# A change to a kernel

A Trainium2 kernel in raw Bass. Each change is traced through the code before it is run; then its result is given, and at the end why.

## The inputs

From the reference program:

~~~python
D_MODEL = 1024
BATCH = 1
SEQ = 256
DEPTH = 2
GRID_W = 64
CTX_LEN = 256
HEAD_DIM = 64
ROPE_THETA = 10000.0
Q_BLOCK = 128
EPS = 1e-6
B_WIDTH = D_MODEL // 4
B_GROUPS = 4
B_GROUP_DIM = B_WIDTH // B_GROUPS
POOL_WINDOWS = (2, 4, 8, 16)
A_WIDTH = D_MODEL - B_WIDTH
A_Q_HEADS = A_WIDTH // HEAD_DIM
A_KV_HEADS = A_Q_HEADS // 3
A_GROUP = A_Q_HEADS // A_KV_HEADS
A_KV_WIDTH = A_KV_HEADS * HEAD_DIM
A_IN_WIDTH = A_WIDTH + 2 * A_KV_WIDTH + B_WIDTH
D_CH = D_MODEL // 4
C_QK_DIM = HEAD_DIM
C_V_DIM = 2 * HEAD_DIM
C_WIDTH = D_MODEL - D_CH
C_HEADS = C_WIDTH // C_V_DIM
CONV_WIDTH = 31
C_IN_WIDTH = 3 * C_WIDTH + 2 * D_CH
FFN_HIDDEN = -(-8 * D_MODEL // (3 * 256)) * 256
ALPHA = (2.0 * DEPTH) ** 0.25
BETA = (8.0 * DEPTH) ** -0.25
F32 = jnp.float32
N_MEM = 256
N_MIXERS = 2
D_MIX = D_MODEL
ML_HEADS = 4
ML_HEAD_DIM = 192
ML_WIDTH = ML_HEADS * ML_HEAD_DIM
ML_CHUNK = 64
RG_WIDTH = 768
RG_BLOCKS = 8
RG_BLOCK_DIM = RG_WIDTH // RG_BLOCKS
RG_CONV = 4
RG_C = 8.0
def setup_inputs(seed=0):
    out = dict(first_inputs(seed))
    for name, value in second_inputs(seed + 1).items():
        if name != "x":
            out[name + "_2"] = value
    return out
def setup_inputs(seed=0):
    import zlib
    import numpy as np
    out = dict(_drawn_inputs(seed))
    spreads = {}
    factors = {'ab_q_gain': 8.0,
     'ab_k_gain': 8.0,
     'ab_pool_scale': 8.0,
     'cd_lambda_q1': 4.581,
     'cd_lambda_k1': 8.0,
     'cd_lambda_q2': 8.0,
     'cd_lambda_k2': 8.0,
     'cd_subln_gain': 8.0,
     'cd_conv_b': 8.0,
     'cd_conv_ln_g': 8.0,
     'cd_conv_ln_b': 8.0,
     'ada_b': 4.349,
     'mlstm_norm_g_2': 8.0,
     'rglru_conv_b_2': 7.358,
     'rglru_b_a_2': 22.698,
     'rglru_b_x_2': 8.0,
     'ln1_b_2': 3.363,
     'peer_w_q_2': 7.512,
     'peer_subkeys_2': 7.503,
     'peer_u_2': 8.0,
     'peer_v_2': 7.542,
     'ln2_b_2': 3.558}
    for name, (base, spread) in spreads.items():
        noise = np.random.default_rng([zlib.crc32(name.encode()), seed]).standard_normal(out[name].shape)
        drawn = base * np.exp(spread * noise) if base else spread * noise
        out[name] = __import__('jax').numpy.asarray(drawn.astype(out[name].dtype))
    for name, factor in factors.items():
        out[name] = (out[name] * factor).astype(out[name].dtype)
    return out
~~~

## The kernel

This version passes the check below. Parts that the changes do not touch are left out, as marked.

~~~python
import math
from contextlib import ExitStack
import numpy as np
import concourse.bass as bass
from concourse import mybir
ALU = mybir.AluOpType
ACT = mybir.ActivationFunctionType
F32 = mybir.dt.float32
F32R = mybir.dt.float32r
BF16 = mybir.dt.bfloat16
U32 = mybir.dt.uint32
AX_X = mybir.AxisListType.X
P = 128
D = 1024
T = 256
KD = D // P
DEPTH = 2
HD = 64
FFN = 2816
FH = FFN // P
# ... lines 21 to 33 left out
PH = 8
KEYS = 128
# ... lines 36 to 38 left out
R = 6
SPLIT = 3
QUARTER = D // 4
PHASES = 3
CTX, LAT = 0, 1
Q_ORDER = [0, 3, 1, 4, 2, 5, 6, 9, 7, 10, 8, 11]
def const_layout():
    at, off = {}, 0
# ... lines 47 to 49 left out
        at[name] = (off, off + n)
# ... lines 51 to 53 left out
    at, off = {}, 0
# ... lines 55 to 61 left out
        at[name] = (off, off + n)
        off += n
    return at, off
def stage_list():
    s = [("lambda", "va")]
    for l in range(2):
        s += [("ada0", "pav")] if l == 0 else []
        s += [("modulate0", "av")] if l == 0 else []
# ... lines 70 to 77 stand in the diff
        s += [(f"attend{l}", "pav"), (f"out{l}{LAT}", "pavg")]
    return s
# ... lines 80 to 99 left out
ROPE = {0: [(j, T) for j in range(8)], 1: [(j, 0) for j in range(6)] + [(j, T) for j in range(6, 12)]}
def project_tiles(l):
    return [(first + m, t0, nt, form) for first, n, t0, nt, form, _ in PROJECT[l] for m in range(n)]
QUERIES = 2 * PH
# ... lines 104 to 112 stand in the diff
        blocks.append((f"project{l}", tensor, 1, n))
        for _ in range(ADA_AFTER[l][n]):
# ... lines 115 to 133 left out
    return weight_blocks(tensor) + (QUERIES if tensor.startswith("peer") else 0)
def weight_blocks(tensor):
    return TILES[tensor.rstrip("01")]
def first_block(stage):
    total = 0
    for name, tensor, n, *_ in WEIGHTS:
        if name == stage:
            return total
        total += blocks_of(tensor, n)
    raise KeyError(stage)
# ... lines 144 to 149 left out
def after_output(stage, t, unit):
    return t * (unit + 1) + (first_block(stage) + 3 * unit + 1)
def split_before(stage):
    total = 0
    for name, tensor, n, *_ in WEIGHTS:
        if name == stage:
# ... lines 156 to 162 stand in the diff
        self.eng, self.sem, self.n = eng, sem, 0
    def __call__(self, ins):
# ... lines 165 to 169 left out
        self.at = 0
    def steps(self, eng, n, unit, step, phases=2):
        per = math.lcm(R // math.gcd(R, unit), phases)
        if self.at == 0 and n > per:
            self.steps(eng, per, unit, step, phases)
            self.steps(eng, n - per, unit, lambda i, par, b: step(i + per, par, b), phases)
            return
        turns = n // per
        if turns < 2:
            turns = 0
        base = self.at
        def blocks(k, it):
            out = []
            for b in range(unit):
                s = base + k * unit + b
                out.append((s % R, s // R + it * (per * unit // R), s + it * (per * unit), s % SPLIT))
            return out
        if turns:
            with eng.Fori(0, turns) as it:
                for k in range(per):
                    step(it * per + k, k % phases, blocks(k, it))
        for i in range(turns * per, n):
            step(i, i % phases, blocks(i, 0))
        self.at += n * unit
def program(nc, a, out, spread_rows):
    ctx = ExitStack()
    with ctx:
        def sb(name, shape, dt=F32):
            return ctx.enter_context(nc.sbuf_tensor(name, shape, dt))
        def sem(name):
            return ctx.enter_context(nc.semaphore(name))
        C_AT, C_N = const_layout()
        Q_AT, Q_N = param_layout()
        ring = sb("ring", [P, R, D])
# ... lines 204 to 217 left out
        x_split = sb("x_split", [P, 2, KD, T], F32R)
        h_split = sb("h_split", [P, PHASES, 2, T], F32R)
        ps = ctx.enter_context(nc.psum_tensor("ps", [P, 8, 512], F32))
# ... lines 221 to 223 left out
        def const(name, rows=P, lo_row=0):
            lo, hi = C_AT[name]
            return consts[lo_row:lo_row + rows, lo:hi]
        def param(name, i=0, rows=P, n=1):
            lo = Q_AT[name][0] + i
# ... lines 229 to 293 left out
        block_used = sem("block_used")
# ... lines 295 to 307 left out
        w_high, w_low = sem("weights_high"), sem("weights_low")
# ... lines 309 to 331 left out
        coef_made, coef_high, coef_ready, gelu_made = (sem(n) for n in (
# ... lines 333 to 342 left out
        def rg_sum(g):
            bank = (0, 1, 2, 3, 6, 7, 0, 1)[g // 2]
            return ps[0:RB, bank, (g % 2) * T:(g % 2 + 1) * T]
        def enter(eng, name):
            for e in "pavg":
                n = stages_of(e, name)
                if n:
                    eng.wait_ge(stage[e], n)
# ... lines 351 to 386 left out
        def out_tiles(l, n):
            lo = n * T if l == 0 else 0
            if l < 3:
                return [(mixed[:, k, lo:lo + T], P) for k in range(KD)]
            return [(mixed[:, k, 0:T], P) for k in (8, 9)] + [(mixed[0:RB, k, 0:T], RB) for k in range(NRB)]
# ... lines 392 to 399 left out
        def _(sp):
# ... lines 401 to 404 left out
            def fetch(t, i, blk):
                slot, _, seq, _ = blk
                src = t[i, :, :] if isinstance(i, int) else t[bass.ds(i, 1), :, :].rearrange("o p n -> (o p) n")
                if not isinstance(seq, int) or seq >= R:
                    sp.wait_ge(block_used, seq - (R - 1))
                sp.dma_start(ring[0:t.shape[1], slot, 0:t.shape[2]], src).then_inc(filled[slot], 16)
# ... lines 411 to 424 left out
            def stream_peer(l):
# ... lines 426 to 433 left out
                def routed_rows(j):
                    if j % READ == 4 and j // READ + 1 < -(-KEYS // READ):
                        sp.wait_ge(coef_made, KEYS * l + j - 4 + 1)
# ... lines 437 to 457 left out
        def _(pool):
# ... lines 459 to 527 left out
            for e in "pav":
                pool.wait_ge(stage[e], stages_of(e, f"out3{LAT}") + 1)
            pool.dma_start(out, x[:, LAT, :, :]).then_inc(stored, 16)
            pool.wait_ge(stored, 16)
        @block.tensor
        def _(pe):
            place = RingPlace()
            n_out = [0, 0]
            n_unit, n_ln, n_hid, n_mean, n_back, n_split, n_tile = [0], [0], [0], [0], [0], [0], [0]
            mm = nc.tensor.matmul
            def leave():
                pe.drain().then_inc(stage["p"], 1)
            def wait_filled(blk):
                slot, turn, _, _ = blk
                pe.wait_ge(filled[slot], (turn + 1) * 16)
            def ada_block(l, n, k, blk):
# ... lines 544 to 548 left out
                last.then_inc(block_used, 1)
# ... lines 550 to 556 left out
            def ada(l):
# ... lines 558 to 569 left out
                def one(n, par, b):
                    for k in range(KD):
# ... lines 572 to 575 left out
                        last.then_inc(block_used, 1)
# ... lines 577 to 583 left out
            def project(src, runs, fresh=False):
                for run, (_, n, t0, nt, form, width) in enumerate(runs):
                    def one(m, par, b):
# ... lines 587 to 605 left out
                        last.then_inc(block_used, 1)
# ... lines 607 to 619 left out
            def project_early(l):
                if l == 0:
                    enter(pe, "project0")
                tiles = project_tiles(l)
                out0, rope0 = len(project_tiles(0)) * l, len(ROPE[0]) * l
                def product(n, b):
                    _, t0, nt, form = tiles[n]
                    wait_filled(b)
                    if n >= 2:
                        pe.wait_ge(early_out, out0 + n - 1)
# ... lines 630 to 641 left out
                    last.then_inc(block_used, 1)
# ... lines 643 to 648 left out
                def partner(i):
# ... lines 650 to 652 left out
                    else:
                        pe.wait_ge(early_out, out0 + GLU + i + 1)
# ... lines 655 to 746 left out
            def passes(dst, w, at, rhs, first, final, shared=False):
                for i, (wp, rp) in enumerate(((0, 0), (0, 1), (1, 0))):
# ... lines 749 to 756 stand in the diff
                    if i == 0:
                        wait_filled(b[0])
                    else:
                        pe.wait_ge(w_low, base + i)
# ... lines 761 to 775 stand in the diff
                              start=(k == 0), stop=(k == KD - 1))
                last.then_inc(ln_var, 1)
                n_ln[0] += 1
            def token_rows(ph, b, first, final):
                for r in range(2):
                    for c in range(2):
                        for i, (hp, wp) in enumerate(((0, 0), (0, 1), (1, 0))):
                            last = mm(ps[:, 2 * r + c, :], h_split[:, ph, hp, r * P:(r + 1) * P],
                                      w_split[:, b[3], wp, c * 512:(c + 1) * 512],
                                      start=(first and i == 0), stop=(final and i == 2),
                                      skip_group_check=True)
                        if final and (r, c) != (1, 1):
                            last.then_inc(bank_ready, 1)
# ... lines 789 to 795 stand in the diff
                        split_ready(k)
                        for j, b in enumerate(blks):
                            if k == 0:
                                pe.wait_ge(w_low, b[2] + (w_base + 1))
                            last = passes(ps[:, 4, j * T:(j + 1) * T], b[3], k * P, [x_split[:, i, k, :] for i in range(2)],
                                          k == 0 and j == 0, k == KD - 1, shared=True)
                            if k == KD - 1:
                                last.then_inc(block_used, 1)
                    n_split[0] += 1
                def go_in(t, ph, blks):
                    if not isinstance(t, int) or t >= PHASES:
                        pe.wait_ge(hid_ready, t + (base - 2))
                    for j, b in enumerate(blks):
                        pe.wait_ge(w_low, b[2] + (w_base + 1))
                        for k in range(KD):
                            last = passes(ps[:, 4 + ph, j * T:(j + 1) * T], b[3], k * P,
                                          [x_split[:, i, k, :] for i in range(2)], k == 0, k == KD - 1)
                        last.then_inc(block_used, 1)
                def go_out(t, ph, b, first=False, final=False):
                    pe.wait_ge(hid_ready, t + (base + 1))
                    pe.wait_ge(w_low, b[2] + (w_base + 1))
# ... lines 817 to 820 left out
                place.steps(pe, 1, unit, lambda _, ph, b: go_in_first(b))
                place.steps(pe, 1, unit, lambda _, ph, b: go_in(1, 1, b))
                place.steps(pe, 1, unit + 1, lambda i, ph, b: both(0, 0, b, first=True))
                place.steps(pe, n - 3, unit + 1, lambda i, ph, b: both(i + 1, (ph + 1) % PHASES, b), PHASES)
                for t in (n - 2, n - 1):
# ... lines 826 to 833 stand in the diff
                    for r in range(2):
                        last = nc.tensor.transpose(wide[:, m, r * P:(r + 1) * P], by_token[:, r, m * P:(m + 1) * P],
# ... lines 836 to 923 left out
            def peer(l):
                name = f"hidden{l}"
                pe.wait_ge(subk_loaded, 16 * (l - 1))
                lb = l - 2
                base, first, w_base = 2 * PH * lb, first_block(name), split_before(name)
                def query(m, b):
# ... lines 930 to 935 left out
                    last.then_inc(block_used, 1)
                def score(m):
                    pe.wait_ge(q_kept, base + m + 1)
                    if m >= 4:
                        pe.wait_ge(k_best, PH * lb + m // 2 - 1)
# ... lines 941 to 944 left out
                def go_in(u, bank, blk, split):
                    if not isinstance(u, int) or u >= 2:
                        pe.wait_ge(gelu_made, u + (KEYS * lb - 1))
                    pe.wait_ge(w_low, split)
                    for k in range(KD):
# ... lines 950 to 958 stand in the diff
                    for half in range(2):
                        bank = 2 * (s % 2) + half
                        if s >= 2:
                            pe.wait_ge(g_kept, 2 * U_SPREAD * lb + 2 * (s - 2) + half + 1)
# ... lines 963 to 967 left out
                def turn_picks():
                    pe.wait_ge(k_pick, l - 1)
                    for t in range(2):
                        for i in range(3):
                            last = mm(single[:, t, i * P:(i + 1) * P], picks[:, i, t, :], const("ident"),
# ... lines 973 to 998 stand in the diff
                        turn_picks()
                    if 0 <= u - (QUERIES + U_PICK) < U_SPREAD:
                        spread(u - (QUERIES + U_PICK))
                    early_input(u)
# ... lines 1003 to 1009 stand in the diff
                place.steps(pe, 1, 1, lambda _, par, b: go_out(KEYS - 1, (KEYS - 1) % PHASES, b[0], final=True))
                turn_back(by_token_at[False])
                norm(name)
                leave()
            ada(0)
            for l in range(2):
                project_early(l)
                attend(l)
                if l == 0:
# ... lines 1019 to 1027 stand in the diff
                    project(x[:, LAT, :, :], PROJECT[2])
                else:
                    project(x[:, LAT, :, :], PROJECT[3][0:2], fresh=True)
                    rglru_gates(True)
                    project(x[:, LAT, :, :], PROJECT[3][2:3])
# ... lines 1033 to 1063 left out
        def _(act):
# ... lines 1065 to 1067 left out
            def leave():
                act.drain().then_inc(stage["a"], 1)
            def project(name, runs, at, done):
                done += first_block(name)
                for first, n, _, nt, _, width in runs:
                    def one(i):
                        for par in range(2):
                            act.wait_ge(block_used, 2 * i + (done + par + 1))
                            lo = at + (first + par) * 512
# ... lines 1077 to 1122 left out
            def project_early(l):
                enter(act, f"project{l}")
                for n, (j, _, nt, _) in enumerate(project_tiles(l)):
                    act.wait_ge(block_used, product_block(l, n) + 1)
# ... lines 1127 to 1156 left out
            def keep_ada(l, n, done):
                act.wait_ge(block_used, done)
# ... lines 1159 to 1161 left out
            def heads_squares(name, tiles):
                enter(act, name)
                for i in range(len(tiles) + 1):
                    if i < len(tiles):
# ... lines 1166 to 1168 left out
                        f(work[:, (i % 2) * 512:(i % 2) * 512 + n], tiles[i], ACT.Square).then_inc(squared, 1)
# ... lines 1170 to 1177 left out
            def attend(l):
# ... lines 1179 to 1217 left out
                heads(n - 1)
                n_unit[0] += n
                leave()
            def shifted(s, ln, k12, k):
                f(x[:, s, k, :], res[:, k, :], ACT.Identity, bias=param(f"ln{ln}b{k12}", k)).then_inc(ln_x, 1)
            def norm(name, s, ln, k12, follow=None, prepare=None):
                if prepare:
                    prepare()
                for q in range(4):
                    act.wait_ge(ln_centred, 4 * n_ln[0] + q + 1)
                    f(work[:, q * 2 * T:(q + 1) * 2 * T].rearrange("p (k t) -> p k t", k=2), res[:, 2 * q:2 * q + 2, :],
                      ACT.Square).then_inc(ln_squared, 1)
                act.wait_ge(ln_var, n_ln[0] + 1)
                root(work[:, 4096:4096 + T], pair[:, 1, 0:T], 0 if ln < 2 else 1)
                for k in range(KD):
                    act.wait_ge(ln_scaled, KD * n_ln[0] + k + 1)
                    if follow != "shift":
                        shifted(s, ln, k12, k)
                    if follow == "shift":
                        f(x_split[:, 0, k, :], h2[:, k, :], ACT.Identity, bias=cols[:, 104 + k:105 + k]).then_inc(x_high, 1)
                    elif follow == "split":
                        f(x_split[:, 0, k, :], res[:, k, :], ACT.Identity, bias=param(f"ln{ln}b{k12}", k)).then_inc(x_high, 1)
                n_ln[0] += 1
            def high_of(b, lag, rows=P):
                slot, turn, seq, w = b
                act.wait_ge(filled[slot], (turn + 1) * 16)
                act.wait_ge(block_used, seq - lag)
                f(w_split[0:rows, w, 0, :], ring[0:rows, slot, :], ACT.Copy).then_inc(w_high, 1)
            def out_highs(name, tiles):
                place.at = first_block(name) + 1
                for i in range(1, len(tiles)):
                    tile, rows = tiles[i]
                    place.steps(act, 1, 1, lambda _, par, b: high_of(b[0], SPLIT - 1, rows))
                    f(h_split[0:rows, i % PHASES, 0, :], tile, ACT.Copy).then_inc(tile_high, 1)
            def first_highs(name):
                place.at = first_block(name)
# ... lines 1254 to 1259 stand in the diff
                base = n_hid[0]
                def high(b):
                    high_of(b, SPLIT - 1)
                def later(lo, hi):
                    for k in range(lo, hi):
                        act.wait_ge(ln_later, KD * n_later[0] + k + 1)
                        shifted(s, l, 1, k)
                    if (l, s) == (0, LAT):
                        modulate(1, lo, hi)
                    n_later[0] += hi == KD
                def one(t, ph):
                    act.wait_ge(block_used, after_input(name, t, unit))
                    if not isinstance(t, int) or t >= PHASES:
                        act.wait_ge(hid_ready, t + (base - 2))
                    f(gate[:, ph, :], ps[:, 4 + ph, T:2 * T], ACT.Silu).then_inc(gate_ready, 1)
                hidden_steps(act, place, name, n, unit, high, one, later)
# ... lines 1276 to 1282 stand in the diff
                        act.wait_ge(bank_ready, 3 * n_back[0] + i + 1)
                    else:
                        act.wait_ge(block_used, first_block(name) + blocks_in(name))
                    f(by_token[:, i // 2, (i % 2) * 512:(i % 2 + 1) * 512], ps[:, i, :], ACT.Copy).then_inc(rows_kept, 1)
                n_back[0] += 1
            def peer(l):
                name = f"hidden{l}"
                lb = l - 2
                first, w_base = first_block(name), split_before(name)
                high = high_of
                def gelu(u, at, bank, used):
                    act.wait_ge(block_used, used)
                    if not isinstance(u, int) or u >= AHEAD:
                        act.wait_ge(coef_made, u + (KEYS * lb + 1 - AHEAD))
                    dst = early[:, at, :] if isinstance(at, int) else \
                        early[:, bass.ds(at, 1), :].rearrange("p o t -> p (o t)")
                    f(dst, ps[:, 4 + bank, 0:T], ACT.Gelu).then_inc(gelu_made, 1)
                def early_gelu(u):
                    gelu(u, u, u % 2, first + (2 * u + 2 if u < QUERIES else u + QUERIES + 1))
                def spread_kept(s):
                    for half in range(2):
                        n = 2 * U_SPREAD * lb + 2 * s + half
                        act.wait_ge(g_ready, n + 1)
                        if s % 2 == 0 and half == 0 and s >= 4:
                            act.wait_ge(g_stored[s // 2 % 2], 16 * (T // WRITE // 2 * lb + s // 4))
# ... lines 1308 to 1310 left out
                    if s % 2:
                        act.wait_ge(g_kept, 2 * U_SPREAD * lb + 2 * s + 2)
                        act.dma_start(spread_rows[lb][:, s // 2, :, :], staged[:, s // 2 % 2, :, :])\
                            .then_inc(g_stored[s // 2 % 2], 16)
                for m in range(QUERIES):
                    act.wait_ge(block_used, first + 2 * m + 1)
                    if m >= 4:
                        act.wait_ge(k_score, 2 * PH * lb + m - 3)
# ... lines 1319 to 1321 left out
                for u in range(QUERIES, AHEAD - 2):
# ... lines 1323 to 1328 left out
                    if u == QUERIES + U_PICK - 2:
                        for t in range(2):
                            act.wait_ge(k_turn, 2 * lb + t + 1)
# ... lines 1332 to 1356 left out
            for l in range(2):
# ... lines 1358 to 1362 left out
                if l == 0:
                    enter(act, "modulate0")
                    modulate(0)
                    leave()
                project_early(l)
                attend(l)
# ... lines 1369 to 1375 stand in the diff
            for l in (2, 3):
                enter(act, f"project{l}")
# ... lines 1378 to 1386 left out
                if l == 2:
# ... lines 1388 to 1407 left out
                    leave()
# ... lines 1409 to 1415 stand in the diff
            chain = Chain(dve, chain_v)
            place = RingPlace()
            n_unit, n_ln, n_follow, n_hid, n_sq, n_root, n_back, n_tile = [0], [0], [0], [0], [0], [0], [0], [0]
            v = nc.vector
            def leave():
                dve.drain().then_inc(stage["v"], 1)
# ... lines 1422 to 1444 left out
            def project_early(l):
# ... lines 1446 to 1465 left out
                else:
                    conv_taps(2 * len(ROPE[1]), CONV)
                    dve.wait_ge(conv_p, 1)
                    v.tensor_tensor(conved, conved, over(ps[:, 2, 0:T], 2), ALU.subtract).then_inc(conv_v, 1)
# ... lines 1470 to 1533 left out
            def biased(l, n):
# ... lines 1535 to 1542 left out
                if n in (1, 4):
                    dve.wait_ge(ada_out, 6 * l + n + 1)
                    v.tensor_scalar(mod[:, l, n * KD:(n + 1) * KD, :], mod[:, l, n * KD:(n + 1) * KD, :], 1.0, None,
# ... lines 1546 to 1552 stand in the diff
                    complete(name, k)
                    v.scalar_tensor_tensor(res[:, k, :], wide[:, k, :], mod[:, l, part_ * KD + k, j:j + 1],
                                           res[:, k, :], ALU.mult, ALU.add).then_inc(res_ready, 1)
            def complete(name, k):
                if name.startswith("hidden"):
# ... lines 1558 to 1561 left out
                else:
                    dve.wait_ge(block_used, first_block(name) + blocks_in(name))
# ... lines 1564 to 1568 left out
            def norm(name, s, ln, k12, follow=None, prepare=None):
                gain, shift = param(f"ln{ln}g{k12}", n=KD), param(f"ln{ln}b{k12}", n=KD)
                dve.wait_ge(ln_mean, n_ln[0] + 1)
                for q in range(4):
                    two = res[:, 2 * q:2 * q + 2, :]
                    v.tensor_tensor(two, two, over(pair[:, 0, 0:T], 2), ALU.subtract).then_inc(ln_centred, 1)
                if prepare:
                    prepare()
                if follow == "shift":
                    j = 1 if s == CTX else 0
                    scale2, shift2 = mod[:, ln, 4 * KD:5 * KD, j], mod[:, ln, 3 * KD:4 * KD, j]
                    v.tensor_tensor(cols[:, 96:96 + KD], gain, scale2, ALU.mult)
                    chain(v.tensor_tensor(cols[:, 104:104 + KD], shift, scale2, ALU.mult))
                    chain(v.tensor_tensor(cols[:, 104:104 + KD], cols[:, 104:104 + KD], shift2, ALU.add))
                    gain, shift = cols[:, 96:96 + KD], cols[:, 104:104 + KD]
                inverse_root(work[:, 4096:4096 + T])
                dve.wait_ge(ln_centred, 4 * (n_ln[0] + 1))
                scaled = h2 if follow == "shift" else res
                def low(k):
                    dve.wait_ge(x_high, KD * n_follow[0] + k + 1)
                    v.scalar_tensor_tensor(x_split[:, 1, k, :], scaled[:, k, :], shift[:, k:k + 1],
                                           x_split[:, 0, k, :].bitcast(F32), ALU.add, ALU.subtract).then_inc(x_low, 1)
                for k in range(KD):
                    v.scalar_tensor_tensor(scaled[:, k, :], res[:, k, :], gain[:, k:k + 1],
                                           work[:, 4096:4096 + T], ALU.mult, ALU.mult).then_inc(ln_scaled, 1)
                    if follow and k:
                        low(k - 1)
                if follow:
                    low(KD - 1)
                    n_follow[0] += 1
                n_ln[0] += 1
            def out_lows(name, tiles):
                place.at = first_block(name) + 1
                base = split_before(name)
                for i in range(1, len(tiles)):
                    tile, rows = tiles[i]
                    place.steps(dve, 1, 1, lambda _, par, b: low_of(b[0], base + i, rows))
                    dve.wait_ge(tile_high, n_tile[0] + i)
                    v.tensor_tensor(h_split[0:rows, i % PHASES, 1, :], tile, h_split[0:rows, i % PHASES, 0, :].bitcast(F32),
                                    ALU.subtract).then_inc(tile_low, 1)
                n_tile[0] += len(tiles) - 1
            def first_lows(name):
                place.at = first_block(name)
                w_base = split_before(name) - first_block(name)
# ... lines 1613 to 1621 stand in the diff
                v.tensor_tensor(w_split[0:rows, w, 1, :], ring[0:rows, slot, :], w_split[0:rows, w, 0, :].bitcast(F32),
                                ALU.subtract).then_inc(w_low, 1)
            def hidden(name, n, unit, l):
                base, w_base = n_hid[0], split_before(name) - first_block(name)
                def low(b):
                    low_of(b, b[2] + (w_base + 1))
                def later(lo, hi):
                    for k in range(lo, hi):
                        v.scalar_tensor_tensor(res[:, k, :], res[:, k, :], param(f"ln{l}g1", k),
                                               work[:, 4096:4096 + T], ALU.mult, ALU.mult).then_inc(ln_later, 1)
                def one(t, ph):
                    dve.wait_ge(gate_ready, t + (base + 1))
                    swiglu(t, ph).then_inc(hid_made, 1)
                    dve.wait_ge(hid_made, t + (base + 1))
                    if not isinstance(t, int) or t >= PHASES:
                        dve.wait_ge(block_used, after_output(name, t - PHASES, unit))
                    v.tensor_copy(h_split[:, ph, 0, :], hid[:, ph, :]).then_inc(hid_high, 1)
                    dve.wait_ge(hid_high, t + (base + 1))
                    v.tensor_tensor(h_split[:, ph, 1, :], hid[:, ph, :], h_split[:, ph, 0, :].bitcast(F32),
                                    ALU.subtract).then_inc(hid_ready, 1)
                hidden_steps(dve, place, name, n, unit, low, one, later)
                n_hid[0] += n
# ... lines 1644 to 1785 left out
            def peer(l):
                name = f"hidden{l}"
                lb = l - 2
                base, first, w_base = PH * lb, first_block(name), split_before(name)
                low = low_of
# ... lines 1791 to 1847 left out
                by_head = top_w.rearrange("p t (h k) -> p h t k", h=PH)
                dve.wait_ge(k_place, base + PH)
# ... lines 1850 to 1856 stand in the diff
                chain(v.reciprocal(top_sum, top_sum))
                v.tensor_tensor(picks[:, 2].rearrange("p t (h k) -> p t h k", h=PH), w,
                                top_sum.unsqueeze(3).to_broadcast([P, 2, PH, TOPK]), ALU.mult)
# ... lines 1860 to 1870 stand in the diff
                    if s >= 2:
                        dve.wait_ge(g_ready, 2 * (n - 1))
                    v.tensor_tensor(hot_j[:, b], places, over(keys[:, 1, at], KEYS), ALU.is_equal).then_inc(hot_j_made, 1)
                    v.tensor_tensor(hot_i[:, b], over(key_row, GROUP),
                                    keys[:, 0, at].unsqueeze(2).to_broadcast([P, GROUP, KEYS]), ALU.is_equal)
# ... lines 1876 to 1884 left out
                def weighed(j, blk, lag):
                    if j % READ == 0:
                        g = j // READ
                        dve.wait_ge(g_read[g % 2], 16 * ((6, 5)[g % 2] * lb + g // 2 + 1))
                    dve.wait_ge(gelu_made, j + (KEYS * lb + 1))
# ... lines 1890 to 1893 left out
                    dve.wait_ge(coef_made, j + (KEYS * lb + 1))
                    dve.wait_ge(block_used, blk[2] - lag)
                    v.tensor_copy(h_split[:, ph, 0, :], coef[:, ph, :]).then_inc(coef_high, 1)
                    dve.wait_ge(coef_high, j + (KEYS * lb + 1))
                    v.tensor_tensor(h_split[:, ph, 1, :], coef[:, ph, :], h_split[:, ph, 0, :].bitcast(F32),
                                    ALU.subtract).then_inc(coef_ready, 1)
# ... lines 1900 to 1909 stand in the diff
                for j in range(PAIRS, KEYS):
                    place.steps(dve, 1, 1, lambda _, par, b: tail(j, b[0]))
                plain_sum(name)
                norm(name, LAT, l, 2)
# ... lines 1914 to 1938 left out
            def rows(n):
                dve.wait_ge(block_used, first_block("ada0") + (n + 1) * KD)
# ... lines 1941 to 1958 left out
            for l in range(2):
# ... lines 1960 to 1967 left out
                else:
# ... lines 1969 to 1975 stand in the diff
                    hidden(f"hidden{l}{s}", FH, 2, l)
                    gated_sum(f"hidden{l}{s}", s, l, 5)
# ... lines 1978 to 1984 stand in the diff
                    mlstm()
# ... lines 1986 to 1988 left out
                attend(l)
# ... lines 1990 to 1996 stand in the diff
    c = np.zeros((P, n), np.float32)
    def put(name, value):
        lo, hi = at[name]
        c[:value.shape[0], lo:hi] = value.reshape(value.shape[0], -1)
# ... lines 2001 to 2022 left out
    for g, w in enumerate(WINDOWS):
        lo, hi = np.clip(pos - w // 2, 0, T), np.clip(pos + (w - 1 - w // 2) + 1, 0, T)
# ... lines 2025 to 2050 left out
def lay_out(i):
    a = {}
    a["consts"] = constants()
    at, n = param_layout()
    prm = np.zeros((P, n), np.float32)
    def put(name, value):
        lo, hi = at[name]
# ... lines 2058 to 2069 left out
    for g in range(4):
        lo = (g % 2) * 64
# ... lines 2072 to 2138 left out
~~~

## The check

Each version is built for the chip and then run in the instruction-level simulator with its race detector on. The run must end, and the outputs must be finite and agree with the reference within bounds. A version can fail by a data race, a semaphore race, a deadlock, NaN or inf, wrong values, a read of memory that it has not written, or a refusal by the build. The simulator fills memory that was never written with NaN and refuses most reads of bytes that still belong to an earlier tile.

## Change 1, to the kernel above

~~~diff
--- before.py
+++ after.py
@@ -70,8 +70,7 @@
         s += [(f"project{l}", "pav")]
         s += [(f"attend{l}", "pavg" if l == 0 else "pav")]
         s += [("pool", "pv")] if l == 0 else [("subln", "pav")]
-        for n in ((CTX, LAT) if l == 0 else (LAT,)):
-            s += [(f"out{l}{n}", "pav")]
+        s += [(f"out{l}{CTX if l == 0 else LAT}", "pav")]
     for l in (2, 3):
         s += [(f"project{l}", "pav")]
         s += [("mlstm", "pavg"), ("mlstm_norm", "pav")] if l == 2 else []
@@ -104,9 +103,12 @@
 AHEAD = 60
 U_PICK, U_SPREAD = 8, 32
 EARLY = 2 * QUERIES + (AHEAD - QUERIES)
+PLAIN = [u for u in range(AHEAD) if u < 1 or QUERIES <= u < QUERIES + U_PICK or QUERIES + U_PICK <= u < QUERIES + U_PICK + U_SPREAD and u % 3 == 0]
 PAIRS = KEYS - AHEAD
 TILES = {"ffn": 3 * FH, "peer": 2 * KEYS}
 READ, WRITE = 12, 16
+def splits_to(u):
+    return u - sum(p < u for p in PLAIN)
 def project_weights(l, tensor, n_products):
     blocks, at = [], ADA_FIRST[l]
     for n in range(n_products):
@@ -156,7 +158,7 @@
             return total
         if name.startswith("out"):
             total += n - (tensor != "rg_out_r")
-        total += 0 if n else weight_blocks(tensor)
+        total += 0 if n else weight_blocks(tensor) - (len(PLAIN) if tensor.startswith("peer") else 0)
     raise KeyError(stage)
 class Chain:
     def __init__(self, eng, sem):
@@ -749,8 +751,10 @@
                     last = mm(dst, w_split[:, w, wp, at:at + P], rhs[rp], start=(first and i == 0),
                               stop=(final and i == 2), skip_group_check=shared)
                 return last
-            def out_project(name, tiles):
-                enter(pe, name)
+            def out_project(name, tiles, lo=0, hi=None):
+                hi = len(tiles) if hi is None else hi
+                if lo == 0 and name != f"out0{LAT}":
+                    enter(pe, name)
                 base = split_before(name)
                 def one(i, par, b):
                     rhs, rows = tiles[i]
@@ -761,15 +765,18 @@
                         pe.wait_ge(tile_low, n_tile[0] + i)
                     last = accumulate(i, rhs, b[0], rows, i == len(tiles) - 1)
                     last.then_inc(block_used, 1)
-                for i in range(len(tiles)):
+                for i in range(lo, hi):
                     place.steps(pe, 1, 1, lambda _, par, b: one(i, par, b))
-                n_tile[0] += len(tiles) - 1
-                norm(name)
-            def norm(name):
+                if hi == len(tiles):
+                    n_tile[0] += len(tiles) - 1
+                    norm(name)
+            def norm(name, between=None):
                 for k in range(KD):
                     pe.wait_ge(res_ready, KD * n_ln[0] + k + 1)
                     last = mm(pair[:, 0, 0:T], const("mean_d"), res[:, k, :], start=(k == 0), stop=(k == KD - 1))
                 last.then_inc(ln_mean, 1)
+                if between:
+                    between()
                 for k in range(KD):
                     pe.wait_ge(ln_squared, 4 * n_ln[0] + k // 2 + 1)
                     last = mm(pair[:, 1, 0:T], const("mean_d"), work[:, k * T:(k + 1) * T],
@@ -789,7 +796,7 @@
                 last.then_inc(block_used, 1)
             def split_ready(k):
                 pe.wait_ge(x_low, KD * n_split[0] + k + 1)
-            def hidden(name, n, unit):
+            def hidden(name, n, unit, between=None):
                 base, w_base = n_hid[0], split_before(name) - first_block(name)
                 def go_in_first(blks):
                     for k in range(KD):
@@ -826,8 +833,9 @@
                     place.steps(pe, 1, 1, lambda _, ph, b, t=t: go_out(t, t % PHASES, b[0], final=(t == n - 1)))
                 n_hid[0] += n
                 turn_back(by_token_at[True])
-                norm(name)
-                leave()
+                norm(name, between)
+                if between is None:
+                    leave()
             def turn_back(by_token):
                 pe.wait_ge(rows_kept, 4 * (n_back[0] + 1))
                 for m in range(KD):
@@ -950,9 +958,22 @@
                         last = passes(ps[:, 4 + bank, 0:T], blk[3], k * P, [x_split[:, i, k, :] for i in range(2)],
                                       k == 0, k == KD - 1)
                     last.then_inc(block_used, 1)
+                def plain_in(u, blk):
+                    wait_filled(blk)
+                    if u >= 2:
+                        pe.wait_ge(gelu_made, u + (KEYS * lb - 1))
+                    for k in range(KD):
+                        last = mm(ps[:, 4 + u % 2, 0:T], ring[:, blk[0], k * P:(k + 1) * P], x[:, LAT, k, :],
+                                  start=(k == 0), stop=(k == KD - 1))
+                    last.then_inc(block_used, 1)
+                def early_in(u, blk):
+                    if u in PLAIN:
+                        plain_in(u, blk)
+                    else:
+                        go_in(u, u % 2, blk, w_base + splits_to(u) + 1)
                 def go_out(j, ph, blk, opens=False, final=False):
                     pe.wait_ge(coef_ready, j + (KEYS * lb + 1))
-                    pe.wait_ge(w_low, blk[2] + (w_base - first - QUERIES + 1))
+                    pe.wait_ge(w_low, blk[2] + (w_base - first - EARLY + splits_to(AHEAD) + 1))
                     token_rows(ph, blk, opens, final)
                 def spread(s):
                     pe.wait_ge(hot_ready, U_SPREAD * lb + s + 1)
@@ -973,26 +994,26 @@
                                       start=True, stop=True)
                         last.then_inc(k_turn, 1)
                 def early_input(u):
-                    place.steps(pe, 1, 1, lambda _, par, b: go_in(u, u % 2, b[0], b[0][2] + (w_base - first - QUERIES + 1)))
+                    place.steps(pe, 1, 1, lambda _, par, b: early_in(u, b[0]))
                 def first_query_and_input(b):
                     wait_filled(b[0])
-                    pe.wait_ge(w_low, w_base + 1)
+                    wait_filled(b[1])
                     for k in range(KD):
-                        split_ready(k)
                         x_ready(k)
                         query_last = mm(single[:, 0, 0:T], ring[:, b[0][0], k * P:(k + 1) * P], x[:, LAT, k, :],
                                         start=(k == 0), stop=(k == KD - 1))
                         if k == KD - 1:
                             query_last.then_inc(block_used, 1)
-                        input_last = passes(ps[:, 4, 0:T], b[1][3], k * P, [x_split[:, i, k, :] for i in range(2)],
-                                            k == 0, k == KD - 1)
+                        input_last = mm(ps[:, 4, 0:T], ring[:, b[1][0], k * P:(k + 1) * P], x[:, LAT, k, :],
+                                        start=(k == 0), stop=(k == KD - 1))
                     input_last.then_inc(block_used, 1)
-                    n_split[0] += 1
                 place.steps(pe, 1, 2, lambda _, par, b: first_query_and_input(b))
+                split_ready(KD - 1)
+                n_split[0] += 1
                 score(0)
                 for m in range(1, QUERIES):
                     place.steps(pe, 1, 1, lambda _, par, b: query(m, b[0]))
-                    place.steps(pe, 1, 1, lambda _, par, b: go_in(m, m % 2, b[0], w_base + m + 1))
+                    place.steps(pe, 1, 1, lambda _, par, b: early_in(m, b[0]))
                     score(m)
                 for u in range(QUERIES, AHEAD):
                     if u == QUERIES + U_PICK - 3:
@@ -1003,7 +1024,7 @@
                 pe.wait_ge(g_kept, 2 * U_SPREAD * (lb + 1))
                 def both(j, ph, bank, b, opens=False):
                     go_out(j, ph, b[0], opens)
-                    go_in(j + AHEAD, bank, b[1], b[1][2] + (w_base - first - QUERIES + 1))
+                    go_in(j + AHEAD, bank, b[1], b[1][2] + (w_base - first - EARLY + splits_to(AHEAD) + 1))
                 place.steps(pe, 1, 2, lambda _, par, b: both(0, 0, 0, b, opens=True))
                 place.steps(pe, PAIRS - 1, 2, lambda i, par, b: both(i + 1, (par + 1) % PHASES, (par + 1) % 2, b), 6)
                 place.steps(pe, AHEAD - 1, 1, lambda i, par, b: go_out(i + PAIRS, (par + PAIRS) % PHASES, b[0]), 6)
@@ -1019,9 +1040,14 @@
                     pool_mix()
                 else:
                     means("subln", "mean_128", T, 6)
-                for n in ((CTX, LAT) if l == 0 else (LAT,)):
-                    out_project(f"out{l}{n}", out_tiles(l, n))
-                    hidden(f"hidden{l}{n}", FH, 2)
+                tiles = lambda n: out_tiles(l, n)
+                if l == 0:
+                    out_project(f"out0{CTX}", tiles(CTX))
+                    hidden(f"hidden0{CTX}", FH, 2, lambda: out_project(f"out0{LAT}", tiles(LAT), 0, 2))
+                    out_project(f"out0{LAT}", tiles(LAT), 2)
+                else:
+                    out_project(f"out1{LAT}", tiles(LAT))
+                hidden(f"hidden{l}{LAT}", FH, 2)
             for l in (2, 3):
                 if l == 2:
                     gates()
@@ -1254,6 +1280,8 @@
                 for _ in range(SPLIT):
                     place.steps(act, 1, 1, lambda _, par, b: high_of(b[0], SPLIT - 1))
             def ahead(l, u):
+                if u in PLAIN:
+                    return
                 place.at = first_block(f"hidden{l}") + (2 * u + 1 if u < QUERIES else u + QUERIES)
                 place.steps(act, 1, 1, lambda _, par, b: high_of(b[0], 5 if 0 < u < QUERIES else SPLIT - 1))
             def hidden(name, n, unit, s, l):
@@ -1276,7 +1304,8 @@
                 n_hid[0] += n
                 keep_rows(name, by_token_at[True])
                 norm(name, s, l, 2)
-                leave()
+                if s == LAT:
+                    leave()
             def keep_rows(name, by_token):
                 for i in range(4):
                     if i < 3:
@@ -1369,7 +1398,8 @@
                 if l == 1:
                     heads_squares("subln", [mixed[:, h, 0:T] for h in range(6)])
                 for n in ((CTX, LAT) if l == 0 else (LAT,)):
-                    enter(act, f"out{l}{n}")
+                    if (l, n) != (0, LAT):
+                        enter(act, f"out{l}{n}")
                     out_highs(f"out{l}{n}", out_tiles(l, n))
                     norm(f"out{l}{n}", n, l, 1, "shift", lambda: first_highs(f"hidden{l}{n}"))
                     hidden(f"hidden{l}{n}", FH, 2, n, l)
@@ -1409,7 +1439,7 @@
                 attend(l)
                 enter(act, f"out{l}{LAT}")
                 out_highs(f"out{l}{LAT}", out_tiles(l, LAT))
-                norm(f"out{l}{LAT}", LAT, l, 1, "split", lambda: (ahead(l, 0), ahead(l, 1)))
+                norm(f"out{l}{LAT}", LAT, l, 1, "split", lambda: ahead(l, 1))
                 peer(l)
         @block.vector
         def _(dve):
@@ -1546,7 +1576,7 @@
                                     ALU.add)
             def gated_sum(name, s, l, part_):
                 j = 1 if s == CTX else 0
-                if name.startswith("hidden"):
+                if name.startswith("hidden") or name == f"out0{LAT}":
                     dve.wait_ge(ln_x, KD * n_ln[0])
                 chain(v.tensor_scalar(res[:, :, :], x[:, s, :, :], ALPHA, None, ALU.mult))
                 for k in range(KD):
@@ -1613,9 +1643,11 @@
                 for _ in range(SPLIT):
                     place.steps(dve, 1, 1, lambda _, par, b: low_of(b[0], b[0][2] + (w_base + 1)))
             def early_low(l, u):
+                if u in PLAIN:
+                    return
                 name = f"hidden{l}"
                 place.at = first_block(name) + (2 * u + 1 if u < QUERIES else u + QUERIES)
-                place.steps(dve, 1, 1, lambda _, par, b: low_of(b[0], split_before(name) + u + 1))
+                place.steps(dve, 1, 1, lambda _, par, b: low_of(b[0], split_before(name) + splits_to(u) + 1))
             def low_of(b, split, rows=P):
                 slot, _, _, w = b
                 dve.wait_ge(w_high, split)
@@ -1850,7 +1882,6 @@
                 v.tensor_tensor(by_head, top, top[:, :, :, 0:1].to_broadcast([P, PH, 2, TOPK]), ALU.subtract)\
                     .then_inc(k_shift, 1)
                 key_of(PH - 2)
-                early_low(l, QUERIES + 4)
                 dve.wait_ge(k_exp, l - 1)
                 w = top_w.rearrange("p t (h k) -> p t h k", h=PH)
                 chain(v.tensor_reduce(top_sum, w, AX_X, ALU.add))
@@ -1860,11 +1891,8 @@
                 key_of(PH - 1).then_inc(k_pick, 1)
                 v.tensor_copy(key_row, const("iota"))
                 v.tensor_copy(places, const("iota").unsqueeze(2).to_broadcast([P, KEYS, GROUP]))
-                early_low(l, QUERIES + 5)
-                early_low(l, QUERIES + 6)
                 dve.wait_ge(k_keep, 2 * (l - 1))
                 tables()
-                early_low(l, QUERIES + 7)
                 def hot(s):
                     b, at = s % 2, slice(s * GROUP, (s + 1) * GROUP)
                     n = U_SPREAD * lb + s
@@ -1900,10 +1928,10 @@
                 def both(j, b):
                     weighed(j, b[0], 5)
                     for blk in b:
-                        low(blk, blk[2] + (w_base - first - QUERIES + 1))
+                        low(blk, blk[2] + (w_base - first - EARLY + splits_to(AHEAD) + 1))
                 def tail(j, blk):
                     weighed(j, blk, 2)
-                    low(blk, blk[2] + (w_base - first - QUERIES + 1))
+                    low(blk, blk[2] + (w_base - first - EARLY + splits_to(AHEAD) + 1))
                 place.at = first + EARLY
                 for j in range(PAIRS):
                     place.steps(dve, 1, 2, lambda _, par, b: both(j, b))
@@ -1969,7 +1997,8 @@
                     heads_norm("subln", [mixed[:, h, 0:T] for h in range(6)], param("subln"), 1.0 - LAM_INIT)
                 for s in ((CTX, LAT) if l == 0 else (LAT,)):
                     j = 1 if s == CTX else 0
-                    enter(dve, f"out{l}{s}")
+                    if (l, s) != (0, LAT):
+                        enter(dve, f"out{l}{s}")
                     out_lows(f"out{l}{s}", out_tiles(l, s))
                     gated_sum(f"out{l}{s}", s, l, 2)
                     norm(f"out{l}{s}", s, l, 1, "shift", lambda: first_lows(f"hidden{l}{s}"))
@@ -1978,7 +2007,8 @@
                     norm(f"hidden{l}{s}", s, l, 2)
                     if (l, s) == (0, LAT):
                         modulate(1)
-                    leave()
+                    if s == LAT:
+                        leave()
             for l in (2, 3):
                 if l == 2:
                     gates()
@@ -1990,7 +2020,7 @@
                 enter(dve, f"out{l}{LAT}")
                 out_lows(f"out{l}{LAT}", out_tiles(l, LAT))
                 plain_sum(f"out{l}{LAT}")
-                norm(f"out{l}{LAT}", LAT, l, 1, "split", lambda: (early_low(l, 0), early_low(l, 1)))
+                norm(f"out{l}{LAT}", LAT, l, 1, "split", lambda: early_low(l, 1))
                 peer(l)
 def constants():
     at, n = const_layout()
~~~

### Trace

1. Hunks in order.
 - `stage_list`: layer 0 gets one stage, `out0{CTX}`, instead of two. Layer 1 keeps `out1{LAT}`.
 - `PLAIN`, `splits_to`, `split_before`: some early peer inputs are no longer split, so the `w_low`/`w_high` counts shrink.
 - PE `out_project`: gains `lo`, `hi`; `enter`, the `n_tile` update and `norm` become conditional.
 - PE `norm`: `between` runs after `ln_mean` and before the `ln_var` product. `hidden` passes it on and skips `leave` when it is set.
 - PE `peer`: `plain_in` reads `ring` and `x`, writes bank 4 or 5, increments `block_used`; the `w_low` targets are rebased; the first input is plain.
 - PE main: tiles 0 and 1 of `out0{LAT}` go inside the norm of `hidden0{CTX}`.
 - ACT and DVE: `ahead` and `early_low` skip plain units; `leave` and `enter` are merged for layer 0; `gated_sum` waits `ln_x` for `out0{LAT}` too; rebased targets; `prepare` does unit 1 only.

2. Count of `PLAIN`. Unit 0 is one. Units 16 to 23 are eight. From 24 to 55 the multiples of 3 are 24, 27, ..., 54, which are eleven. The total is 20, so `splits_to(60)` = 40. A peer stage now has 256 − 20 = 236 splits, and `split_before` subtracts the same 20. The conditional expression parses as `0 if n else (weight_blocks - ...)`, so the query and output entries are not disturbed.

3. Targets after the early part. The first block after it is `first + EARLY` = first + 76. The old target was w_base + 76 − 16 + 1 = w_base + 61, the 61st split. The new one is w_base + 76 − 76 + 40 + 1 = w_base + 41, the first split after 40. For unit 1 it is w_base + 1, for unit 15 w_base + 15, and for unit 25 `splits_to(25)` = 25 − 10 = 15, giving w_base + 16. These form one consecutive sequence, used alike by `early_in`, `early_low` and `low_of`'s `w_high` wait.

4. Could a skipped split upset the reuse of `w_split`? The slot is `s % SPLIT` by block number. Unit 1 is block first + 3, in the slot of first − 3, and `high_of` with lag 5 waits `block_used` ≥ first − 2, meaning block first − 3 is used. For u ≥ 16 lag 2 waits for block seq − 3. Skipped blocks only leave a slot idle, and `block_used` still counts them because `plain_in`, and `first_query_and_input` for unit 0, end with a `then_inc(block_used, 1)`.

5. `plain_in` operands: `ring` F32 and `x` F32 in SBUF, output `ps[:, 4 + u % 2, 0:T]`, 256 fp32 values in one 2 KiB bank. This is the operand form that the query product already has. Bytes of `ring` are covered by `wait_filled(blk)`; bytes of `x` by `x_ready(k)` for all eight k in `first_query_and_input`, earlier on the same queue. The bank's previous reader is covered by `gelu_made` ≥ u + 128·lb − 1, so unit u − 2 has been read. `start=(k == 0)` opens the accumulation.

6. The first `go_in` now reads `x_split` after `split_ready(KD - 1)`, i.e. `x_low` ≥ 8·n_split + 8. DVE's `low(k)` waits `x_high` for the same k, so both halves of all eight tiles are written before unit 1 multiplies them. The per-k waits that went away are subsumed by this one.

7. Stage counts of the merge. PE leaves once, after `hidden0{LAT}`, since `between is None` there. ACT and DVE leave only for `s == LAT`. Layer 1 leaves once as well. Each engine thus increments `stage` once for each stage listed. How `stages_of` treats an absent name is left out, but the three printed `enter` calls for `out0{LAT}` are all skipped.

8. Is `wide` free when the moved tiles write it? `between` runs after the loop waiting `res_ready` for k = 0 to 7. Each of those increments is on DVE's `scalar_tensor_tensor` that reads `wide[:, k, :]` in `gated_sum`. All readers of the previous sum are therefore done when tile 0 opens the new one.

9. Now the inputs of the moved tiles. `out_project(f"out0{LAT}", tiles(LAT), 0, 2)` runs `range(0, 2)`, so i = 0 and i = 1. For i = 0 PE takes `wait_filled(b[0])`; sp only needs `block_used` to advance, which it has. For i = 1 PE takes `pe.wait_ge(w_low, base + i)` and then `pe.wait_ge(tile_low, n_tile[0] + i)`. `out_tiles(0, CTX)` has KD = 8 tiles, so `n_tile[0]` is 7 after `out0{CTX}` and the second wait wants 8.

10. Who raises `tile_low` to 8? Only `out_lows`: the first call, for CTX, gives 7; the eighth increment is i = 1 of the call for LAT. In DVE's loop that call comes in the next trip, after `norm(f"hidden{l}{s}", s, l, 2)` of CTX. It also waits `tile_high` ≥ 8 and `w_high` ≥ base + 1, raised by ACT's `out_highs` for LAT.

11. Where is ACT at that time? Its loop runs `out_highs`, `norm`, `hidden` for CTX, then the same for LAT. Inside `hidden` for CTX it ends with `norm(name, s, l, 2)`, with no `prepare`. After the four squares it executes `act.wait_ge(ln_var, n_ln[0] + 1)`, with n_ln = 1, hence 2. The `out_highs` for LAT stands behind that wait on the same in-order queue.

12. Who raises `ln_var` to 2? PE's `norm`, by `last.then_inc(ln_var, 1)` after the second product loop. In the new code that loop comes after `between()`. So PE at tile 1 waits for ACT's high halves through DVE, while ACT waits for PE's `ln_var`.

13. Could an earlier split satisfy PE? For `w_low`, `base` counts the splits through the 66 of `hidden0{CTX}`, and the last `go_out` waits exactly that total; base + 1 is the next one. Even were that count met, `tile_low` would still be 7. Neither ACT's nor DVE's printed `hidden` or `norm` makes tile 1 of LAT; `later` handles only the layer-norm shift and `modulate` on ACT and the layer-norm gain and root on DVE. Nothing printed breaks the cycle. Tile 0 alone would not need these engines.

14. Remaining places. `gated_sum` for `out0{LAT}` waits `ln_x` ≥ KD·n_ln before overwriting `res`, so ACT's `shifted` reads of the CTX result are finished. The removed `early_low` calls are for units 0 and 20 to 23, all in `PLAIN`.

15. Weighing. The peer rewrite is consistent in counts, slots and banks. The moved `out0{LAT}` tiles form a cycle met in layer 0 on every schedule, before any peer code: PE at `tile_low`/`w_low`, ACT at `ln_var`, DVE in the CTX norm or at `out_lows`. The forecast is a hang.

Verdict before the run: it deadlocks (chance of passing: 4 in 100).

### Result

The version deadlocked.

~~~text
DeadlockException: Deadlock detected!
simulate(): machine quiescent with 15 timeline(s) still parked — deadlock:
  Core 0: DVE waits for ACT, ACT waits for PE, PE waits for DVE.
  The program has branches, so an instruction said to be still to come may never run.
  Core 0: DVE is stuck at I-18791 (Reciprocal, kernel.py:1455): rooted (Sem205) i
~~~

## Trying a fix

Steps 9 to 12 found this cycle. The message's DVE, ACT, PE ring is DVE at `Reciprocal` (kernel.py:1455, likely `inverse_root`), ACT at `ln_var` 2, and PE at tile 1, whose `tile_low` wait wants 8. The rest is cut. Only tile 0 needs neither engine, so `between` may hold only that.

~~~diff
--- before.py
+++ after.py
@@ -1044,6 +1044,6 @@
                 if l == 0:
                     out_project(f"out0{CTX}", tiles(CTX))
-                    hidden(f"hidden0{CTX}", FH, 2, lambda: out_project(f"out0{LAT}", tiles(LAT), 0, 2))
-                    out_project(f"out0{LAT}", tiles(LAT), 2)
+                    hidden(f"hidden0{CTX}", FH, 2, lambda: out_project(f"out0{LAT}", tiles(LAT), 0, 1))
+                    out_project(f"out0{LAT}", tiles(LAT), 1)
                 else:
                     out_project(f"out1{LAT}", tiles(LAT))
~~~

Tile 0 waits only for its ring block, so PE reaches the `ln_var` product; ACT and DVE then finish the CTX norm and split tile 1. Tiles 1 to 7 follow once each, and `n_tile` still grows by 7. `wide` is free by the `res_ready` waits. The risk is what the hang hid: left-out uses of the dropped stage, and the peer rewrite, whose printed counts 20, 40 and 236 agree. Chance of passing: 80 in 100.

The patched version passed the check.

The run confirms that the layer-0 cycle is gone and that no other fault stops this input; the patched version was not run on a chip. The patch cures the fault and adds no wait. It gives up tile 1 inside the norm and keeps tile 0 there. That tile 0 waits only for its ring block rests partly on `accumulate`, which is left out. Another place to mend would be the split of tile 1 on ACT and DVE, which could run as the `prepare` of the CTX norm, ahead of ACT's wait for `ln_var`.

## Why change 1 failed

The deciding rule comes from the code: each engine meets its waits in program order, so a wait whose increment stands behind another engine's wait closes a loop once that wait needs work queued behind the first. Before the change, `out_project` began after the whole norm, with `ln_var` already raised. A chip would hang too; the Trainium skill's page on debugging hangs names unsatisfiable semaphore waits as a cause.

The trace in hindsight. The forecast was right, by the right cause. Steps 9 to 12 decided it, and they hold. Recounted: 20 plain units, 40 early splits, 236 splits per peer stage, 66 for `hidden0{CTX}`. Step 15 left DVE "in the CTX norm or at `out_lows`"; the `Reciprocal` in the message points to the norm, likely. Of PE's two waits in step 9, `w_low` comes first, so PE likely stood there. Step 8 rests on `accumulate`, left out, for tile 0 writing `wide`; step 7 on `stages_of`. The patched version keeps tile 0 in `between` and the peer rewrite, so the places closed in steps 2 to 8 and 14 passed together in the simulator, none of them tested alone.

To carry over. When one engine's work is moved between two products of a handshake, list every semaphore the moved work waits on and check that the engine raising it gets there without needing the later product; here tile 0 passed that test and tile 1 did not.
